# A change to a kernel

A Trainium2 kernel in raw Bass. Each change is traced through the code before it is run; then its result is given, and at the end why.

## The inputs

From the reference program:

~~~python
D_MODEL = 2048
BATCH = 1
SEQ = 512
DEPTH = 1
DEC_BATCH = 8
DEC_SEQ = 4
PAST_LEN = 1024
PAGE_SIZE = 128
HEAD_DIM = 128
N_HEADS = D_MODEL // HEAD_DIM
N_KV_HEADS = N_HEADS // 4
GROUP = N_HEADS // N_KV_HEADS
Q_DIM = N_HEADS * HEAD_DIM
KV_DIM = N_KV_HEADS * HEAD_DIM
QKV_DIM = Q_DIM + 2 * KV_DIM
D_FF = 4 * D_MODEL
N_MIXERS = 2
N_FOX_LAYERS = (DEPTH + 1) // 2
FOX_Q_BLOCK = 128
MOBA_BLOCK = 256
MOBA_TOPK = 3
MOBA_Q_BLOCK = 32
FGATE_BIAS = 3.0
RMS_EPS = 1e-6
F32 = jnp.float32
kernel_name = "fox_moba_hybrid_decode_step"
_drawn_inputs = setup_inputs
def setup_inputs(seed: int = 0) -> dict:
    key = jax.random.key(seed)
    ks = jax.random.split(key, 20)
    n_pages = PAST_LEN // PAGE_SIZE
    n_used = DEC_BATCH * n_pages
    n_pool = n_used + n_used // 4
    nrm = jax.random.normal
    x_prompt = nrm(ks[0], (BATCH, SEQ, D_MODEL), F32)
    x_sample = nrm(ks[1], (DEC_BATCH, DEC_SEQ, D_MODEL), F32)
    cache_k = nrm(ks[2], (DEPTH, n_pool, PAGE_SIZE, N_KV_HEADS, HEAD_DIM), F32)
    cache_v = nrm(ks[3], (DEPTH, n_pool, PAGE_SIZE, N_KV_HEADS, HEAD_DIM), F32)
    cache_logf = jax.nn.log_sigmoid(FGATE_BIAS + nrm(ks[4], (N_FOX_LAYERS, n_pool, PAGE_SIZE, N_HEADS), F32))
    page_table = jax.random.permutation(ks[5], n_pool)[:n_used].reshape(DEC_BATCH, n_pages).astype(jnp.int32)
    attn_norm = 1.0 + 0.02 * nrm(ks[6], (DEPTH, D_MODEL), F32)
    w_qkv = nrm(ks[7], (DEPTH, D_MODEL, QKV_DIM), F32) * D_MODEL ** -0.5
    q_norm = 1.0 + 0.02 * nrm(ks[8], (DEPTH, HEAD_DIM), F32)
    k_norm = 1.0 + 0.02 * nrm(ks[9], (DEPTH, HEAD_DIM), F32)
    w_fgate = nrm(ks[10], (N_FOX_LAYERS, D_MODEL, N_HEADS), F32) * D_MODEL ** -0.5
    b_fgate = FGATE_BIAS + 0.1 * nrm(ks[11], (N_FOX_LAYERS, N_HEADS), F32)
    w_o = nrm(ks[12], (DEPTH, Q_DIM, D_MODEL), F32) * Q_DIM ** -0.5
    mlp_norm = 1.0 + 0.02 * nrm(ks[13], (DEPTH, D_MODEL), F32)
    w_up = nrm(ks[14], (DEPTH, D_MODEL, D_FF), F32) * D_MODEL ** -0.5
    w_down = nrm(ks[15], (DEPTH, D_FF, D_MODEL), F32) * D_FF ** -0.5
    return {"x_prompt": x_prompt, "x_sample": x_sample, "cache_k": cache_k, "cache_v": cache_v,
            "cache_logf": cache_logf, "page_table": page_table, "attn_norm": attn_norm, "w_qkv": w_qkv,
            "q_norm": q_norm, "k_norm": k_norm, "w_fgate": w_fgate, "b_fgate": b_fgate, "w_o": w_o,
            "mlp_norm": mlp_norm, "w_up": w_up, "w_down": w_down}
def setup_inputs(seed=0):
    import zlib
    import numpy as np
    out = dict(_drawn_inputs(seed))
    spreads = {}
    factors = {'attn_norm': 2.779, 'q_norm': 8.0, 'mlp_norm': 3.134}
    for name, (base, spread) in spreads.items():
        noise = np.random.default_rng([zlib.crc32(name.encode()), seed]).standard_normal(out[name].shape)
        drawn = base * np.exp(spread * noise) if base else spread * noise
        out[name] = __import__('jax').numpy.asarray(drawn.astype(out[name].dtype))
    for name, factor in factors.items():
        out[name] = (out[name] * factor).astype(out[name].dtype)
    return out
~~~

## The kernel

This version passes the check below. Parts that the changes do not touch are left out, as marked.

~~~python
from contextlib import ExitStack
import concourse.bass as bass
from concourse import mybir
F32 = mybir.dt.float32
F32R = mybir.dt.float32r
I32 = mybir.dt.int32
ACT = mybir.ActivationFunctionType
ALU = mybir.AluOpType
AX = mybir.AxisListType
P = 128
BIG = 1.0e30
def fox_layer(nc, x_prompt, x_sample, cache_k, cache_v, cache_logf, page_table, attn_norm, w_qkv, q_norm,
              k_norm, w_fgate, b_fgate, w_o, mlp_norm, w_up, w_down,
              y_prompt, y_sample, nk_prompt, nv_prompt, nf_prompt, nk_sample, nv_sample, nf_sample):
    _, SEQ, D = x_prompt.shape
    NB, DS, _ = x_sample.shape
    _, NPOOL, PAGE, NKV, HD = cache_k.shape
    NH = cache_logf.shape[3]
# ... lines 19 to 21 left out
    NS = NB * DS
    T = SEQ + NS
    HALF = T // 2
    QT = SEQ // P
    TT = QT + 1
    KC = D // P
    UC = 8
    FB = UC
    NBLK = DFF // P // FB
    KVC = NKV * HD
# ... lines 32 to 34 left out
    R = 32
    RQ = GRP * DS
    assert PAGE == P and HD == P and SEQ == 4 * P and HALF * 4 <= 2048 and NPG == 8 and KC == 2 * UC
    assert NH == 16 and GRP == 4 and NB == 8 and NKV * R == P and NPG * NH == P
    with ExitStack() as ctx:
# ... lines 40 to 43 left out
        def at(name, shape, dt, offset=None):
            n = 4
            for s in shape[1:]:
                n *= s
            if offset is None:
                offset = top[0]
                top[0] += -(-n // 64) * 64
            return nc.alloc_sbuf_tensor_at(name, shape, dt, offset=offset), offset, offset + n
        xT, _, _ = at("xT", [P, KC, T], F32)
        act_hi, act_at, _ = at("act_hi", [P, KC, T], F32R)
        act_lo, _, act_end = at("act_lo", [P, KC, T], F32R)
        kq, kq_at, _ = at("kq", [P, NKV + NH, T], F32)
        vT, vT_at, _ = at("vT", [P, NKV, T], F32)
        w_raw, _, _ = at("w_raw", [P, 4, UC, P], F32)
        w_hi, _, _ = at("w_hi", [P, 2, UC, P], F32R)
        w_lo, _, _ = at("w_lo", [P, 2, UC, P], F32R)
        tmp_a, tmp_a_at, _ = at("tmp_a", [P, 2, T], F32)
        tmp_b, tmp_b_at, _ = at("tmp_b", [P, 2, T], F32)
        tmp_c, tmp_c_at, _ = at("tmp_c", [P, 2, T], F32)
        ident, _, _ = at("ident", [P, P], F32)
        ones, _, _ = at("ones", [P, P], F32)
        tri, _, _ = at("tri", [P, P], F32)
        earlier, _, _ = at("earlier", [P, P], F32)
        causal, _, _ = at("causal", [P, P], F32)
        expand, _, _ = at("expand", [NH, P], F32)
        own, _, _ = at("own", [P, NB, NB], F32)
        tok_sel, _, _ = at("tok_sel", [P, DS], F32)
        tok_mask, _, _ = at("tok_mask", [P, DS], F32)
        eps_t, _, _ = at("eps_t", [P, 1], F32)
        g_attn, _, _ = at("g_attn", [P, KC], F32)
        g_mlp, _, _ = at("g_mlp", [P, KC], F32)
        g_kq, _, _ = at("g_kq", [P, NKV + NH], F32)
        g_qk1, _, _ = at("g_qk1", [P, 2], F32)
        bf, _, _ = at("bf", [NH, 1], F32)
        pages, _, _ = at("pages", [1, NB * NPG], I32)
        tokc, _, _ = at("tokc", [P, TT + QT, NH], F32)
        nmax, _, _ = at("nmax", [P, 2, QT], F32)
        rsum, _, _ = at("rsum", [P, 2, QT], F32)
        rinv, _, _ = at("rinv", [P, 2, QT], F32)
        pg_off, _, _ = at("pg_off", [P, NB], F32)
        new_sum, _, _ = at("new_sum", [P, NB, DS], F32)
        new_key, _, _ = at("new_key", [P, NB, DS], F32)
        new_q, _, _ = at("new_q", [P, NB], F32)
        s_ckn, _, _ = at("s_ckn", [P, 2, DS], F32)
        s_cq, _, _ = at("s_cq", [P, 2, 1], F32)
        s_nmax, _, _ = at("s_nmax", [P, 2, 1], F32)
        s_nbias, _, _ = at("s_nbias", [P, 2, 1], F32)
        s_rsum, _, _ = at("s_rsum", [P, 2, 1], F32)
        s_rinv, _, _ = at("s_rinv", [P, 2, 1], F32)
        p_new, _, _ = at("p_new", [P, NS], F32)
        p_newT, _, _ = at("p_newT", [NS, P], F32)
        s_outr, _, _ = at("s_outr", [P, P], F32)
        k_pack, _, _ = at("k_pack", [P, 2, NKV, DS], F32)
        q_pack, _, end = at("q_pack", [P, 2, NKV, R], F32)
        assert end <= nc.sbuf_usable_end, (end, nc.sbuf_usable_end)
        x_tok, _, e = at("x_tok", [P, TT, D], F32, act_at)
        assert e <= act_end
        u_hi, _, e = at("u_hi", [P, FB, T], F32R, kq_at)
        u_lo, _, e = at("u_lo", [P, FB, T], F32R, e)
        fz, _, _ = at("fz", [NH, 2, T], F32, tmp_a_at)
        fe, _, _ = at("fe", [NH, 2, T], F32, tmp_b_at)
        lfT, _, o = at("lfT", [NH, T], F32, tmp_c_at)
# ... lines 106 to 113 stand in the diff
        q_st, _, o = at("q_st", [P, 2, SEQ], F32, o)
        v_st, _, o = at("v_st", [P, QT, P], F32, o)
        assert o <= act_end
        v_page, _, o = at("v_page", [P, 2, NPG, KVC], F32, scr)
        kcT, _, o = at("kcT", [P, 2, NKV, 4 * P], F32, o)
        sprob, _, o = at("sprob", [P, 2, PAST + NS], F32, o)
        assert o <= act_end
        k_page, _, o = at("k_page", [P, 4, KVC], F32, vT_at)
        assert o <= vT_at + 4 * NKV * T
        c_dec, _, o = at("c_dec", [P, 2, PAST], F32, tmp_a_at)
        assert o <= tmp_c_at
        spT, _, _ = at("spT", [P, NPG, P], F32, tmp_c_at)
        lf_page, _, _ = at("lf_page", [P, NB * NPG, NH], F32, kq_at + 4 * T * (NKV + NH - 4))
        c_pg, _, _ = at("c_pg", [P, NB, PAGE], F32, kq_at + 4 * T * (NKV + NH - 2))
        ps = ctx.enter_context(nc.psum_tensor("ps", [P, 8, 512], F32))
# ... lines 129 to 134 stand in the diff
            return ps[0:rows, 2 * slot:2 * slot + 2, 0:HALF]
        const_made = sem("const_made")
        const_loaded = sem("const_loaded")
        gains_made = sem("gains_made")
        sel_made = sem("sel_made")
        pages_loaded = sem("pages_loaded")
# ... lines 141 to 157 left out
        acc_free = [sem("acc_free0"), sem("acc_free1")]
# ... lines 159 to 162 left out
        c_stored = sem("c_stored")
# ... lines 164 to 166 left out
        head_done = sem("head_done")
        v_evac = sem("v_evac")
        lf_loaded = sem("lf_loaded")
        kv_turned = sem("kv_turned")
        vtok_made = sem("vtok_made")
        ktok_made = sem("ktok_made")
        kv_stored = sem("kv_stored")
# ... lines 174 to 181 left out
        c_loaded = [sem("c_loaded0"), sem("c_loaded1")]
# ... lines 183 to 185 left out
        max_made = sem("max_made")
# ... lines 187 to 228 left out
        U_V, U_K, U_Q, U_O, U_M = 2, 10, 18, 50, 82
        T_V, T_K, T_Q, T_O, T_M = 1, 5, 9, 25, 41
        BLK_U, BLK_T = 32, 24
        assert U_M + BLK_U * NBLK == 338
        w_f_v = w_fgate[0].rearrange("(k p) n -> p k n", p=P)
        w_qkv_v = w_qkv[0].rearrange("(k p) n -> p k n", p=P)
# ... lines 235 to 239 left out
        def _(sp):
            def load_unit(i, k, src):
                if not isinstance(i, int) or 4 * i + k >= 4:
                    sp.wait_ge(w_lo_made, 4 * i + (k - 3))
                sp.dma_start(w_raw[:, k % 4, :, 0:src.shape[2]], src).then_inc(w_loaded[k % 4], 16)
            def cols(view, half, col):
                return view[:, half * UC:(half + 1) * UC, col:col + P] if isinstance(col, int) else \
                    view[:, half * UC:(half + 1) * UC, bass.ds(col, P)]
            gw = D // 4
            for n in range(4):
                sp.dma_start(x_tok[:, 0:QT, n * gw:(n + 1) * gw],
                             x_prompt[0].rearrange("(t p) d -> p t d", p=P)[:, :, n * gw:(n + 1) * gw]
                             ).then_inc(x_loaded[n], 16)
# ... lines 253 to 268 stand in the diff
                for half in range(2):
                    u = U_V + 2 * n + half
                    load_unit(u // 4, u % 4, cols(w_qkv_v, half, D + KVC + n * P))
            for n in range(NKV):
                for half in range(2):
                    u = U_K + 2 * n + half
                    load_unit(u // 4, u % 4, cols(w_qkv_v, half, D + n * P))
                if n == 0:
                    sp.wait_ge(f_chain, 5)
                    sp.dma_start(c_rows, cT[:, 0:SEQ]).then_inc(c_stored, 16)
            with sp.Fori(0, NH // 2) as i:
                for k in range(4):
                    load_unit(i + (U_Q + k) // 4, (U_Q + k) % 4, cols(w_qkv_v, k % 2, i * (2 * P) + (k // 2) * P))
# ... lines 282 to 287 stand in the diff
            sp.wait_ge(vtok_made, 2 * NKV)
            sp.dma_start(nv_prompt[0, 0].rearrange("(t p) g d -> p t (g d)", p=P), v_tok[:, 0:QT, :]).then_inc(kv_stored, 16)
            sp.dma_start(nv_sample[0].rearrange("b i g d -> (b i) (g d)"), v_tok[0:NS, QT, :]).then_inc(kv_stored, 16)
# ... lines 291 to 304 stand in the diff
                    load_c_row(i, k)
            sp.wait_ge(pages_loaded, 16)
            kp = cache_k[0].rearrange("n p g d -> n p (g d)")
            vp = cache_v[0].rearrange("n p g d -> n p (g d)")
            def page_numbers(i, k, ps_):
                return [sp.value_load(pages[0:1, bass.ds((2 * i + k) * NPG + p, 1)] if not isinstance(i, int) else
                                      pages[0:1, (2 * i + k) * NPG + p:(2 * i + k) * NPG + p + 1],
                                      min_val=0, max_val=NPOOL - 1) for p in ps_]
            def load_v(k, p, reg):
                sp.dma_start(v_page[:, k, p, :], vp[bass.ds(reg, 1)].rearrange("o p f -> p (o f)")
                             ).then_inc(vpage_loaded[k], 16)
            def load_pages(i, k, late):
                regs = page_numbers(i, k, range(NPG))
                for p in range(NPG):
                    if not (isinstance(i, int) and 2 * i + k == 0 and p < 4):
                        sp.wait_ge(k_turned, (2 * i + k) * NPG + (p - 3))
                    sp.dma_start(k_page[:, p % 4, :], kp[bass.ds(regs[p], 1)].rearrange("o p f -> p (o f)")
# ... lines 322 to 326 left out
                    if p == 4 and isinstance(i, int) and 2 * i + k == 0:
                        sp.wait_ge(out_evac, NH)
# ... lines 329 to 364 left out
            for c in range(KC):
# ... lines 366 to 369 left out
                sp.dma_start(y_sample.rearrange("b i d -> (b i) d")[:, c * P:(c + 1) * P],
                             x_tok[0:NS, QT, c * P:(c + 1) * P]).then_inc(y_stored, 16)
            sp.wait_ge(y_stored, 32 * KC)
            sp.wait_ge(kv_stored, 64)
            sp.wait_ge(lf_stored, 32)
        @block.gpsimd
        def _(pool):
            nc.gpsimd.memset(ident[:], 0.0).then_inc(const_made, 1)
# ... lines 378 to 388 left out
            nc.gpsimd.affine_select(out=own[:], in_=ones[:, 0:NB * NB].rearrange("p (a b) -> p a b", a=NB),
                                    compare_op=ALU.is_equal, fill=0.0, base=0,
                                    pattern=[[1, NB], [-1, NB]], channel_multiplier=0).then_inc(const_made, 1)
            nc.gpsimd.affine_select(out=expand[:].rearrange("p (g h i) -> p g h i", g=NKV, i=DS),
                                    in_=ones[0:NH, :].rearrange("p (g h i) -> p g h i", g=NKV, i=DS),
# ... lines 394 to 402 left out
            for d in range(1, NPG):
                pool.wait_ge(const_made, n_const)
                nc.gpsimd.affine_select(out=earlier[:], in_=earlier[:], compare_op=ALU.not_equal, fill=1.0,
                                        base=d * NH, pattern=[[-1, P]], channel_multiplier=1
                                        ).then_inc(const_made, 1)
                n_const += 1
            pool.dma_start(pages[:], page_table.rearrange("(o b) n -> o (b n)", o=1)).then_inc(pages_loaded, 16)
# ... lines 410 to 416 stand in the diff
                            for p in range(NPG)]
                    for p in range(NPG):
                        pool.dma_start(lf_page[:, bass.ds(i * NPG + p, 1), :],
                                       cache_logf[0, bass.ds(regs[p], 1)].rearrange("o p h -> p o h")
                                       ).then_inc(lf_loaded, 16)
            def add_squares(c0):
                for c in range(3, KC, 2):
                    pool.wait_ge(sq_made, c0 + c + 1)
                    if c > 3:
                        pool.wait_ge(sq_added_pool, (c0 // KC) * 7 + (c - 3) // 2)
                    nc.gpsimd.tensor_tensor(tmp_c[:, 1, :], tmp_c[:, 1, :], tmp_b[:, 1, :], ALU.add
                                            ).then_inc(sq_added_pool, 1)
            def lo_of_chunks(n0):
                for c in range(1, KC, 2):
# ... lines 431 to 440 stand in the diff
                               ).then_inc(c_cached, 16)
# ... lines 442 to 448 stand in the diff
                                      if not isinstance(i, int) else kq[:, 4 * i + k + NKV, 0:SEQ]).then_inc(q_staged, 1)
                if later:
                    pool.wait_ge(max_made, 16 * i + 4 * (k - 1))
                pool.wait_ge(c_loaded[k % 2], 32 * i + 16 * (k // 2) + 16)
                nc.gpsimd.tensor_tensor(c_diag[:, k % 2], c_row[:, k % 2].rearrange("p (t s) -> p t s", s=P),
                                        causal[:].unsqueeze(1).to_broadcast([P, QT, P]), ALU.add
                                        ).then_inc(cdiag_made, 1)
                if k == 3:
                    if not isinstance(i, int) or i >= 1:
                        pool.wait_ge(pv_done, 4 * i)
                    nc.gpsimd.tensor_copy(v_st[:], v_tok[:, 0:QT, bass.ds(i * P, P)] if not isinstance(i, int)
                                          else v_tok[:, 0:QT, i * P:(i + 1) * P]).then_inc(v_staged, 1)
            for k in range(4):
                stage(0, k)
            with pool.Fori(1, NKV) as i:
# ... lines 464 to 467 left out
            def pack(i, k):
                c0 = SEQ + 2 * DS * i + DS * k
                if not isinstance(i, int):
                    pool.wait_ge(new_scored, 2 * i + (k - 1))
                src = kq[:, NKV:NKV + NH, c0:c0 + DS] if isinstance(i, int) else kq[:, NKV:NKV + NH, bass.ds(c0, DS)]
                nc.gpsimd.tensor_copy(q_pack[:, k, :, 0:RQ].rearrange("p g (h i) -> p g h i", i=DS),
                                      src.rearrange("p (g h) i -> p g h i", g=NKV))
                nc.gpsimd.tensor_copy(k_pack[:, k], kq[:, 0:NKV, c0:c0 + DS] if isinstance(i, int) else
                                      kq[:, 0:NKV, bass.ds(c0, DS)]).then_inc(q_packed, 1)
# ... lines 477 to 492 left out
        def _(act):
            def split(i, k):
# ... lines 495 to 497 left out
                nc.scalar.copy(w_hi[:, k % 2], w_raw[:, k % 4]).then_inc(w_hi_made, 1)
# ... lines 499 to 510 left out
            def hi_of_chunks(n0):
                for c in range(KC):
                    act.wait_ge(scaled, n0 + c + 1)
                    nc.scalar.copy(act_hi[:, c, :], tmp_a[:, c % 2, :]).then_inc(act_hi_made, 1)
# ... lines 515 to 522 left out
            nc.scalar.copy(halves(fz[:, 0, :]), acc(0, NH)).then_inc(acc_free[0], 1)
# ... lines 524 to 527 left out
            def v_tile(i, k):
# ... lines 529 to 533 left out
                nc.scalar.copy(halves(vT[:, 2 * i + k, :]), acc(t % 2)).then_inc(acc_free[t % 2], 1)
# ... lines 535 to 543 left out
            def kq_tile(i, k, u0, t0, m0):
                u, t, m = u0 + 2 * k, t0 + k, m0 + k
                first = isinstance(i, int) and m + 2 * i == 0
                split(i + (u + 2) // 4, (u + 2) % 4)
                if not first:
                    head_root(2 * i + m - 1)
                split(i + (u + 3) // 4, (u + 3) % 4)
                act.wait_ge(unit_used, 4 * i + u + 2)
                if not (isinstance(i, int) and m + 2 * i < 2):
                    act.wait_ge(head_done, 2 * i + m - 1)
                elif first:
                    act.wait_ge(f_chain, 5)
                nc.scalar.copy(halves(tmp_a[:, m % 2, :]), acc(t % 2))
                nc.scalar.activation(halves(tmp_b[:, m % 2, :]), acc(t % 2), ACT.Square).then_inc(acc_free[t % 2], 1)
            for i in range(NKV // 2):
                for k in range(2):
                    kq_tile(i, k, U_K, T_K, 0)
# ... lines 561 to 572 stand in the diff
                    act.wait_ge(score_done, 16 * i + 4 * k + t + 1)
                    if t == 0 and not isinstance(i, int):
                        act.wait_ge(p_turned, 4 * i + (k - 3))
                    bias = tokc[:, TT + t, bass.ds(4 * i + k, 1)] if not isinstance(i, int) else \
                        tokc[:, TT + t, 4 * i + k:4 * i + k + 1]
                    nc.scalar.activation(probs[:, k, t, 0:w], ps[:, t, 0:w], ACT.Identity, bias=bias, scale=SCALE
                                         ).then_inc(logit_made, 1)
            def exps(i, k):
                if not isinstance(i, int) or 4 * i + k >= 2:
                    act.wait_ge(rinv_made, 4 * i + (k - 1))
                for t in range(QT):
                    w = (t + 1) * P
                    act.wait_ge(max_made, 16 * i + 4 * k + t + 1)
# ... lines 586 to 588 left out
            def take_pT(i, k):
                act.wait_ge(p_turned, 4 * i + k + 1)
                if not isinstance(i, int) or 4 * i + k >= 2:
                    act.wait_ge(pv_done, 4 * i + (k - 1))
                nc.scalar.copy(pT[:, k % 2, 0:4 * P], ps[:, 4, :]).then_inc(pT_act, 1)
            def take_out(i, k):
                act.wait_ge(pv_done, 4 * i + k + 1)
# ... lines 596 to 605 stand in the diff
                    take_out(0, k - 3)
            with act.Fori(1, NKV) as i:
                for k in range(4):
                    logits(i, k)
# ... lines 610 to 617 left out
            def take_kT(i, k, p):
# ... lines 619 to 621 left out
                nc.scalar.copy(kcT[:, p // 4, :, (p % 4) * P:(p % 4 + 1) * P],
# ... lines 623 to 629 left out
            def take_spT(i, k):
# ... lines 631 to 633 left out
                nc.scalar.copy(spT[:].rearrange("p n r -> p (n r)"), psf[:, 5 * 512:7 * 512]).then_inc(spT_made, 1)
# ... lines 635 to 652 left out
            act.wait_ge(s_out, NB)
            for c in range(KC):
                nc.scalar.copy(act_hi[:, c, :], kq[:, NKV + c, :]).then_inc(mix_hi, 1)
            def o_tile(i, k, start):
# ... lines 657 to 659 left out
                act.wait_ge(acc_free[t % 2], i + t // 2 + 1)
                if not start:
                    (act.wait_ge(sq_added_dve, 6 + i) if k == 0 else act.wait_ge(sq_added_pool, 6 + i))
                src = xT[:, 2 * i + k, :] if isinstance(i, int) else \
# ... lines 664 to 673 left out
            def up_tile(j, i, k):
# ... lines 675 to 678 left out
                nc.scalar.activation(halves(tmp_a[:, k, :]), acc(t % 2), ACT.Relu).then_inc(acc_free[t % 2], 1)
# ... lines 680 to 704 left out
        def _(dve):
# ... lines 706 to 712 left out
            for c in range(KC + 1):
                if c < KC:
                    dve.wait_ge(x_turned, c + 1)
                    nc.vector.tensor_copy(xT[:, c, :], psf[:, 1024 * (c % 2):1024 * (c % 2) + T]).then_inc(xT_made, 1)
# ... lines 717 to 720 left out
            def scale_chunks(n, gain):
# ... lines 722 to 724 left out
                for c in range(KC):
# ... lines 726 to 730 left out
                    if c % 2 == 1:
                        dve.wait_ge(act_hi_made, KC * n + c)
# ... lines 733 to 750 left out
            dve.wait_ge(acc_free[0], 1)
# ... lines 752 to 779 left out
            nc.vector.tensor_copy(new_sum[:].rearrange("p b i -> p (b i)"), ps[:, 7, 0:NS]).then_inc(new_spread, 1)
# ... lines 781 to 785 left out
            nc.vector.tensor_tensor(new_sum[:], new_sum[:], tok_sel[:].unsqueeze(1).to_broadcast([P, NB, DS]),
# ... lines 787 to 793 left out
            def norm_head(m, s):
# ... lines 795 to 799 left out
                dst = kq[:, m, :] if isinstance(m, int) else kq[:, bass.ds(m, 1), :].rearrange("p o t -> p (o t)")
                gain = g_kq[:, m:m + 1] if isinstance(m, int) else g_kq[:, bass.ds(m, 1)]
                nc.vector.scalar_tensor_tensor(out=dst, in0=tmp_a[:, s, :], scalar=gain, in1=tmp_c[:, 1, :],
                                               op0=ALU.mult, op1=ALU.mult).then_inc(head_done, 1)
# ... lines 804 to 810 stand in the diff
                split(i + (u + 3) // 4, (u + 3) % 4)
            dve.wait_ge(gains_made, 3)
            dve.wait_ge(c_stored, 16)
# ... lines 814 to 819 stand in the diff
            nc.vector.tensor_copy(pg_off[:], ps[:, 6, 0:NB]).then_inc(csum_evac, 1)
# ... lines 821 to 839 stand in the diff
                    dve.wait_ge(logit_made, 16 * i + 4 * k + t + 1)
                    if t:
                        nc.vector.tensor_tensor(probs[:, k, t, 0:t * P], probs[:, k, t, 0:t * P],
                                                c_row[:, k % 2, 0:t * P], ALU.subtract)
                    ins = nc.vector.tensor_tensor(probs[:, k, t, t * P:(t + 1) * P], probs[:, k, t, t * P:(t + 1) * P],
                                                  c_diag[:, k % 2, t], ALU.subtract)
                    ins.then_inc(bias_sub, 1)
                    dve.wait_ge(bias_sub, 16 * i + 4 * k + t + 1)
                    nc.vector.tensor_reduce(nmax[:, k % 2, t:t + 1], probs[:, k, t, 0:(t + 1) * P], AX.X, ALU.max,
                                            negate=True).then_inc(max_made, 1)
            def normalise(i, k):
# ... lines 851 to 853 left out
                for t in range(QT):
                    w = (t + 1) * P
                    ins = nc.vector.tensor_scalar(probs[:, k, t, 0:w], probs[:, k, t, 0:w],
                                                  rinv[:, k % 2, t:t + 1], None, ALU.mult)
                ins.then_inc(normed, 1)
            def take_pT(i, k):
                dve.wait_ge(p_turned, 4 * i + k + 1)
# ... lines 861 to 871 stand in the diff
                for k in range(4):
                    bias_and_max(i, k)
                    normalise(*((i, k - 1) if k >= 1 else (i - 1, 3)))
# ... lines 875 to 884 left out
            def s_logits(i, k):
                b = 2 * i + k
                sl = (lambda t, n: t[:, b, :] if n else t[:, b:b + 1]) if isinstance(i, int) else \
                    (lambda t, n: t[:, bass.ds(b, 1), :].rearrange("p o i -> p (o i)") if n else t[:, bass.ds(b, 1)])
# ... lines 889 to 906 left out
            def s_spread(i, k):
                dve.wait_ge(s_exp, 2 * i + k + 1)
                b = 2 * i + k
                row = own[:, b, :] if isinstance(i, int) else own[:, bass.ds(b, 1), :].rearrange("p o b -> p (o b)")
                nc.vector.tensor_tensor(p_new[:].rearrange("p (b i) -> p b i", i=DS),
                                        sprob[:, k, PAST:PAST + DS].unsqueeze(1).to_broadcast([P, NB, DS]),
                                        row.unsqueeze(2).to_broadcast([P, NB, DS]), ALU.mult).then_inc(s_pnew, 1)
                nc.vector.reciprocal(s_rinv[:, k], s_rsum[:, k])
            def take_new(i, k):
                dve.wait_ge(s_turned, 2 * i + k + 1)
                nc.vector.tensor_copy(p_newT[:], ps[0:NS, 7, P:2 * P]).then_inc(p_newT_made, 1)
# ... lines 918 to 920 left out
            def s_output(i, k):
# ... lines 922 to 924 left out
                src = ps[:, 7, 2 * P:3 * P].rearrange("p (g r) -> p g r", g=NKV)[:, :, 0:RQ]
                nc.vector.tensor_copy(dst.rearrange("p (g h) i -> p g h i", g=NKV),
                                      src.rearrange("p g (h i) -> p g h i", i=DS)).then_inc(s_out, 1)
# ... lines 928 to 963 left out
            def o_tile(i, k, start):
# ... lines 965 to 970 left out
                nc.vector.tensor_tensor(halves(dst), halves(dst), acc(t % 2), ALU.add).then_inc(acc_free[t % 2], 1)
                if k == 0 and not start:
                    dve.wait_ge(sq_made, KC + 2 * i + k + 1)
# ... lines 974 to 981 left out
            def up_tile(j, i, k):
# ... lines 983 to 986 left out
                dve.wait_ge(acc_free[t % 2], j * (BLK_T // 2) + i + (t // 2 + 1))
# ... lines 988 to 996 left out
            def down_tile(j, i, k, ahead=True):
# ... lines 998 to 1003 left out
                nc.vector.tensor_tensor(halves(dst), halves(dst), acc(t % 2), ALU.add).then_inc(acc_free[t % 2], 1)
# ... lines 1005 to 1015 left out
            for c in range(KC):
                dve.wait_ge(y_turned, c + 1)
                nc.vector.tensor_copy(x_tok[0:NS, QT, c * P:(c + 1) * P],
                                      psf[0:NS, 1024 * (c % 4) + SEQ:1024 * (c % 4) + SEQ + P]).then_inc(y_evac_dve, 1)
        @block.tensor
        def _(pe):
            token_tiles = [(t * P, P) for t in range(QT)] + [(SEQ, NS)]
            pe.wait_ge(const_made, 5)
            for c in range(KC):
# ... lines 1025 to 1028 left out
                for t, (t0, n) in enumerate(token_tiles):
                    o = 1024 * (c % 2) + t0
                    ins = pe.transpose(psf[:, o:o + n], x_tok[0:n, t, c * P:(c + 1) * P], ident[0:n, 0:n])
                ins.then_inc(x_turned, 1)
            def column_sums(srcs, out, signal):
                for a in range(2):
                    for n, src in enumerate(srcs):
                        ins = pe.matmul(out[:, a, :], ones[:], src[:, a * HALF:(a + 1) * HALF],
                                        start=n == 0, stop=n == len(srcs) - 1)
                ins.then_inc(signal, 1)
            def unit(i, k, out, hi, lo, first, last, chunk_waits=None):
                pe.wait_ge(w_lo_made, 4 * i + k + 1)
                s = k % 2
                for c in range(UC):
# ... lines 1043 to 1048 left out
                    for a in range(2):
                        h = hi(c)[:, a * HALF:(a + 1) * HALF]
                        ins = pe.matmul(out[:, a, :], w_lo[:, s, c, :], h, start=False, stop=last and c == UC - 1)
                ins.then_inc(unit_used, 1)
                return ins
            def model_tile(i, u, t, waits=None, between=None, wait_acc=True):
                if wait_acc:
                    pe.wait_ge(acc_free[t % 2], i + t // 2)
                out = acc(t % 2)
                for half in range(2):
                    uu = u + half
                    unit(i + uu // 4, uu % 4, out, lambda c: act_hi[:, half * UC + c, :],
                         lambda c: act_lo[:, half * UC + c, :], half == 0, half == 1,
                         None if waits is None else (lambda c: waits(half * UC + c)))
# ... lines 1063 to 1073 left out
            def turn_gates():
# ... lines 1075 to 1077 left out
                for n in range(TT + QT):
                    t0, w = token_tiles[n] if n < TT else token_tiles[n - TT]
                    src = (lfT if n < TT else cT)[:, t0:t0 + w]
                    pe.transpose(ps[0:w, 6, n * NH:(n + 1) * NH], src, ident[0:NH, 0:NH])
                pe.matmul(ps[:, 7, 0:NS], expand[:], cT[:, SEQ:T], start=True, stop=True).then_inc(f_turned, 1)
# ... lines 1083 to 1086 left out
            def head_sums(i, m):
                t, s = T_K + m, m % 2
                pe.wait_ge(acc_free[t % 2], i + t // 2 + 1)
                if not (isinstance(i, int) and 2 * i + m == 0):
                    pe.wait_ge(head_std, 2 * i + m)
                column_sums([tmp_b[:, s, :]], acc(2), head_ssq)
            def kq_tile(i, k, u0, t0, m0):
                u, t, m = u0 + 2 * k, t0 + k, m0 + k
                first = isinstance(i, int) and m + 2 * i == 0
                model_tile(i, u, t, between=None if first else (lambda: head_sums(i, m - 1)))
# ... lines 1097 to 1102 stand in the diff
                ins = pe.matmul(psf[:, 3072 + b * PAGE:3072 + (b + 1) * PAGE],
                                lf_page[:, b * NPG:(b + 1) * NPG, :].rearrange("p n h -> p (n h)"), tri[:],
                                start=True, stop=True)
# ... lines 1106 to 1124 stand in the diff
            def scores(i, k):
                pe.wait_ge(q_staged, 4 * i + k + 1)
                if not (isinstance(i, int) and 4 * i + k == 0):
                    pe.wait_ge(logit_made, 16 * i + 4 * k)
                for t in range(QT):
                    w = (t + 1) * P
                    keys = kq[:, i, 0:w] if isinstance(i, int) else kq[:, bass.ds(i, 1), 0:w].rearrange("p o s -> p (o s)")
                    pe.matmul(ps[:, t, 0:w], q_st[:, k % 2, t * P:(t + 1) * P], keys, start=True, stop=True
                              ).then_inc(score_done, 1)
            PT_AT = [0, 4 * P, 8 * P, 7 * P]
            def turn_probs(i, k):
# ... lines 1136 to 1139 left out
                for j in range(QT):
                    for t in range(j, QT):
                        o = 4 * 512 + PT_AT[j] + (t - j) * P
                        ins = pe.transpose(psf[:, o:o + P], probs[:, k, t, j * P:(j + 1) * P], ident[:])
                ins.then_inc(p_turned, 1)
            def values(i, k):
# ... lines 1146 to 1150 left out
                for j in range(QT):
                    w = (QT - j) * P
                    ins = pe.matmul(ps[:, 7, j * P:SEQ], v_st[:, j, :], pT[:, k % 2, PT_AT[j]:PT_AT[j] + w],
                                    start=j == 0, stop=j == QT - 1, skip_group_check=True)
                ins.then_inc(pv_done, 1)
# ... lines 1156 to 1171 left out
            pe.wait_ge(out_evac, NH)
            def turn_page(i, k, p):
# ... lines 1174 to 1177 left out
                for g in range(NKV):
                    ins = pe.transpose(ps[:, p % 2, g * P:(g + 1) * P], k_page[:, p % 4, g * P:(g + 1) * P], ident[:])
                ins.then_inc(k_turned, 1)
            def score_half(i, k, half):
# ... lines 1182 to 1188 left out
                for g in range(NKV):
                    ins = pe.matmul(psf[g * R:(g + 1) * R, o:o + 512], q_pack[:, k, g, :], kcT[:, half, g, :],
                                    start=True, stop=True)
                ins.then_inc(half_scored, 1)
            def score_new(i, k):
                for g in range(NKV):
                    ins = pe.matmul(psf[g * R:(g + 1) * R, 2048:2048 + DS], q_pack[:, k, g, :], k_pack[:, k, g, :],
                                    start=True, stop=True)
                ins.then_inc(new_scored, 1)
            def turn_sprob(i, k):
# ... lines 1199 to 1204 left out
                pe.transpose(ps[0:NS, 7, P:2 * P], p_new[:], ident[:]).then_inc(s_turned, 1)
            def s_values(i, k):
# ... lines 1207 to 1213 left out
                for g in range(NKV):
                    ins = pe.matmul(ps[g * R:(g + 1) * R, 7, 0:P], p_newT[:, g * R:(g + 1) * R],
                                    v_tok[0:NS, QT, g * P:(g + 1) * P], start=False, stop=True)
                ins.then_inc(s_pv, 1)
            def turn_out(i, k):
                pe.wait_ge(s_scaled, 2 * i + k + 1)
                pe.transpose(ps[:, 7, 2 * P:3 * P], s_outr[:], ident[:]).then_inc(s_outT, 1)
# ... lines 1221 to 1258 left out
            def up_tiles(j, i, waits=None):
                for k in range(2):
                    u, t = U_M + 2 * k, T_M + k
                    pe.wait_ge(acc_free[t % 2], j * (BLK_T // 2) + i + t // 2)
                    for half in range(2):
                        uu = u + half
                        unit(j * (BLK_U // 4) + i + uu // 4, uu % 4, acc(t % 2),
                             lambda c: act_hi[:, half * UC + c, :], lambda c: act_lo[:, half * UC + c, :],
                             half == 0, half == 1,
                             None if waits is None or k else (lambda c: waits(half * UC + c)))
            def down_tiles(j, i, waits=None):
                for k in range(4):
                    u, t = U_M + 2 * FB + k, T_M + FB + k
                    pe.wait_ge(acc_free[t % 2], j * (BLK_T // 2) + 2 * i + t // 2)
                    unit(j * (BLK_U // 4) + i + u // 4, u % 4, acc(t % 2), lambda c: u_hi[:, c, :],
                         lambda c: u_lo[:, c, :], True, True, waits if k == 0 else None)
            def mlp_block(j, first_waits=None):
                if first_waits is not None:
                    up_tiles(j, 0, first_waits)
                with pe.Fori(1 if first_waits is not None else 0, FB // 2) as i:
# ... lines 1279 to 1285 left out
            pe.wait_ge(acc_free[0], (T_M + NBLK * BLK_T) // 2 + 1)
            pe.wait_ge(acc_free[1], (T_M + NBLK * BLK_T) // 2)
            for c in range(KC):
# ... lines 1289 to 1294 left out
                pe.transpose(psf[0:NS, o + SEQ:o + SEQ + P], xT[:, c, SEQ:T], ident[:]).then_inc(y_turned, 1)
# ... lines 1296 to 1309 left out
    depth, _, _, nkv, hd = inputs["cache_k"].shape
    nfox, _, _, nh = inputs["cache_logf"].shape
# ... lines 1312 to 1318 left out
~~~

## The check

Each version is built for the chip and then run in the instruction-level simulator with its race detector on. The run must end, and the outputs must be finite and agree with the reference within bounds. A version can fail by a data race, a semaphore race, a deadlock, NaN or inf, wrong values, a read of memory that it has not written, or a refusal by the build. The simulator fills memory that was never written with NaN and refuses most reads of bytes that still belong to an earlier tile. The race detector takes semaphore waits and drains, with what follows from them, as order. Queue order serves between TensorE's matmuls and transposes, except in the row-tile case below; on another engine it does not order a compute instruction's write after an earlier compute instruction's read, whatever the distance. It also counts as data races, when nothing orders them, two engines on one PSUM bank and 32-partition quadrant, reads included; two matmuls from different row tiles of one tiling mode into one bank and quadrant; and two Pool instructions in which different Q7 cores both read or both write the same 16 partitions, the cores being counted from each operand's start partition. A wait on an engine's compute instruction covers its earlier compute instructions. Most reads of SBUF or PSUM bytes last written under another tensor's name are refused, padding included.

## Change 1, to the kernel above

~~~diff
--- before.py
+++ after.py
@@ -106,8 +106,8 @@
         cT, _, _ = at("cT", [NH, T], F32, o)
         v_tok, _, o = at("v_tok", [P, TT, KVC], F32, act_at)
         scr = o
-        k_tok, _, _ = at("k_tok", [P, TT, KVC], F32, scr)
         probs, _, o = at("probs", [P, 4, QT, SEQ], F32, scr)
+        k_tok, _, _ = at("k_tok", [P, TT, KVC], F32, o)
         pT, _, o = at("pT", [P, 2, 10 * P], F32, o)
         c_row, _, o = at("c_row", [P, 2, SEQ], F32, o)
         c_diag, _, o = at("c_diag", [P, 2, QT, P], F32, o)
@@ -129,6 +129,7 @@
         psf = ps[:, :, :].rearrange("p b n -> p (b n)")
         c_rows = nc.dram_tensor("c_rows", [NH, SEQ], F32).ap()
         c_cache = nc.dram_tensor("c_cache", [NB, NH, NPG, PAGE], F32).ap()
+        TURN_AT = [3072, 1024, 0]
         def halves(ap):
             return ap.rearrange("p (a n) -> p a n", a=2)
         def acc(slot, rows=P):
@@ -253,16 +254,16 @@
                 sp.dma_start(x_tok[0:NS, QT, n * gw:(n + 1) * gw],
                              x_sample.rearrange("b i d -> (b i) d")[:, n * gw:(n + 1) * gw]
                              ).then_inc(x_loaded[n], 16)
-            load_unit(0, 0, w_f_v[:, 0:UC, :])
-            load_unit(0, 1, w_f_v[:, UC:KC, :])
-            load_unit(0, 2, cols(w_qkv_v, 0, D + KVC))
-            load_unit(0, 3, cols(w_qkv_v, 1, D + KVC))
             with nc.allow_non_contiguous_dma(reason="small vectors, one element a partition"):
                 sp.dma_start(g_attn[:], attn_norm[0].rearrange("(c p) -> p c", p=P)).then_inc(const_loaded, 16)
                 sp.dma_start(g_mlp[:], mlp_norm[0].rearrange("(c p) -> p c", p=P)).then_inc(const_loaded, 16)
                 sp.dma_start(g_qk1[:, 0:1], k_norm.rearrange("o p -> p o")).then_inc(const_loaded, 16)
                 sp.dma_start(g_qk1[:, 1:2], q_norm.rearrange("o p -> p o")).then_inc(const_loaded, 16)
                 sp.dma_start(bf[:], b_fgate.rearrange("o h -> h o")).then_inc(const_loaded, 16)
+            load_unit(0, 0, w_f_v[:, 0:UC, :])
+            load_unit(0, 1, w_f_v[:, UC:KC, :])
+            load_unit(0, 2, cols(w_qkv_v, 0, D + KVC))
+            load_unit(0, 3, cols(w_qkv_v, 1, D + KVC))
             load_unit(1, 0, cols(w_qkv_v, 0, D + KVC + P))
             load_unit(1, 1, cols(w_qkv_v, 1, D + KVC + P))
             for n in range(2, NKV):
@@ -282,6 +283,16 @@
             for u in range(U_O, U_O + 4):
                 k = u - U_O
                 load_unit(u // 4, u % 4, cols(w_o_v, k % 2, (k // 2) * P))
+            sp.wait_ge(c_stored, 16)
+            sp.wait_ge(kv_turned, 1)
+            def load_c_row(i, k):
+                if not isinstance(i, int) or 4 * i + k >= 2:
+                    sp.wait_ge(max_made, 16 * i + 4 * (k - 1))
+                row = c_rows[bass.ds(4 * i + k, 1), :] if not isinstance(i, int) else c_rows[4 * i + k:4 * i + k + 1, :]
+                sp.dma_start(c_row[:, k % 2, :], row.rearrange("o s -> (o s)").partition_broadcast(P)
+                             ).then_inc(c_loaded[k % 2], 16)
+            for k in range(2):
+                load_c_row(0, k)
             sp.wait_ge(tokc_made, 1)
             sp.dma_start(nf_prompt[0, 0].rearrange("(t p) h -> p t h", p=P), tokc[:, 0:QT, :]).then_inc(lf_stored, 16)
             sp.dma_start(nf_sample[0].rearrange("b i h -> (b i) h"), tokc[0:NS, QT, :]).then_inc(lf_stored, 16)
@@ -291,14 +302,7 @@
             sp.wait_ge(ktok_made, 2 * NKV)
             sp.dma_start(nk_prompt[0, 0].rearrange("(t p) g d -> p t (g d)", p=P), k_tok[:, 0:QT, :]).then_inc(kv_stored, 16)
             sp.dma_start(nk_sample[0].rearrange("b i g d -> (b i) (g d)"), k_tok[0:NS, QT, :]).then_inc(kv_stored, 16)
-            sp.wait_ge(c_stored, 16)
-            def load_c_row(i, k):
-                if not isinstance(i, int) or 4 * i + k >= 2:
-                    sp.wait_ge(max_made, 16 * i + 4 * (k - 1))
-                row = c_rows[bass.ds(4 * i + k, 1), :] if not isinstance(i, int) else c_rows[4 * i + k:4 * i + k + 1, :]
-                sp.dma_start(c_row[:, k % 2, :], row.rearrange("o s -> (o s)").partition_broadcast(P)
-                             ).then_inc(c_loaded[k % 2], 16)
-            for k in range(4):
+            for k in range(2, 4):
                 load_c_row(0, k)
             with sp.Fori(1, NKV) as i:
                 for k in range(4):
@@ -410,7 +414,6 @@
             pool.wait_ge(const_loaded, 16 * 5)
             nc.gpsimd.tensor_copy(g_kq[:, 0:NKV], g_qk1[:, 0:1].to_broadcast([P, NKV])).then_inc(gains_made, 1)
             nc.gpsimd.tensor_copy(g_kq[:, NKV:NKV + NH], g_qk1[:, 1:2].to_broadcast([P, NH])).then_inc(gains_made, 1)
-            pool.wait_ge(pages_loaded, 16)
             def load_cached_gates(a, b):
                 with pool.Fori(a, b) as i:
                     regs = [pool.value_load(pages[0:1, bass.ds(i * NPG + p, 1)], min_val=0, max_val=NPOOL - 1)
@@ -431,10 +434,10 @@
                     pool.wait_ge(act_hi_made, n0 + c + 1)
                     nc.gpsimd.tensor_tensor(act_lo[:, c, :], tmp_a[:, 1, :], act_hi[:, c, :], ALU.subtract
                                             ).then_inc(act_lo_pool, 1)
-            load_cached_gates(0, 1)
             add_squares(0)
             lo_of_chunks(0)
-            load_cached_gates(1, NB)
+            pool.wait_ge(pages_loaded, 16)
+            load_cached_gates(0, NB)
             pool.wait_ge(csum_evac, 3)
             for p in range(NPG):
                 pool.dma_start(c_cache[:, :, p, :].rearrange("b h p -> h b p"), c_pg[p * NH:(p + 1) * NH]
@@ -442,7 +445,7 @@
             def stage(i, k):
                 later = not isinstance(i, int) or 4 * i + k >= 2
                 if not later and k == 0:
-                    pool.wait_ge(kv_stored, 64)
+                    pool.wait_ge(kv_turned, 1)
                 if later:
                     pool.wait_ge(score_done, 16 * i + 4 * (k - 1))
                 nc.gpsimd.tensor_copy(q_st[:, k % 2, :], kq[:, bass.ds(4 * i + (k + NKV), 1), 0:SEQ].rearrange("p o s -> p (o s)")
@@ -561,12 +564,14 @@
             with act.Fori(0, NH // 2) as i:
                 for k in range(2):
                     kq_tile(i, k, U_Q, T_Q, NKV)
+            for g in range(NKV):
+                act.wait_ge(kv_turned, g + 1)
+                o = TURN_AT[g % 3]
+                nc.scalar.copy(v_tok[:, 0:QT, g * P:(g + 1) * P],
+                               psf[:, o:o + SEQ].rearrange("p (t d) -> p t d", d=P)).then_inc(vtok_made, 1)
+                nc.scalar.copy(v_tok[0:NS, QT, g * P:(g + 1) * P], psf[0:NS, o + SEQ:o + SEQ + P]
+                               ).then_inc(vtok_made, 1)
             head_root(NKV + NH - 1)
-            for g in range(NKV):
-                act.wait_ge(kv_turned, 2 * g + 1)
-                nc.scalar.copy(v_tok[:, 0:QT, g * P:(g + 1) * P],
-                               psf[:, 0:SEQ].rearrange("p (t d) -> p t d", d=P)).then_inc(vtok_made, 1)
-                nc.scalar.copy(v_tok[0:NS, QT, g * P:(g + 1) * P], psf[0:NS, SEQ:SEQ + P]).then_inc(vtok_made, 1)
             def logits(i, k):
                 for t in range(QT):
                     w = (t + 1) * P
@@ -596,10 +601,11 @@
                 dst = kq[:, bass.ds(4 * i + (k + NKV), 1), 0:SEQ].rearrange("p o s -> p (o s)") \
                     if not isinstance(i, int) else kq[:, 4 * i + k + NKV, 0:SEQ]
                 nc.scalar.copy(dst, ps[:, 7, :]).then_inc(out_evac, 1)
-            act.wait_ge(kv_stored, 64)
             for k in range(4):
                 logits(0, k)
                 exps(0, k)
+                if k == 2:
+                    act.wait_ge(kv_stored, 64)
                 if k >= 2:
                     take_pT(0, k - 2)
                 if k >= 3:
@@ -804,7 +810,7 @@
             def kq_tile(i, k, u0, m0):
                 u, m = u0 + 2 * k, m0 + k
                 split(i + (u + 2) // 4, (u + 2) % 4)
-                if k == 1 and m0:
+                if k == 1 and m0 and not isinstance(i, int):
                     dve.wait_ge(c_cached, 16 * NPG)
                 if not (isinstance(i, int) and m + 2 * i == 0):
                     norm_head(2 * i + (m - 1), (m - 1) % 2)
@@ -814,6 +820,8 @@
             for i in range(NKV // 2):
                 for k in range(2):
                     kq_tile(i, k, U_K, 0)
+            for k in range(2):
+                kq_tile(0, k, U_Q, NKV)
             dve.wait_ge(csum_done, 1)
             nc.vector.tensor_copy(c_pg[:].rearrange("p b n -> p (b n)"), psf[:, 3072:4096]).then_inc(csum_evac, 1)
             dve.wait_ge(csum_done, 2)
@@ -821,19 +829,20 @@
             dve.wait_ge(csum_evac, 2)
             nc.vector.tensor_tensor(c_pg[:], c_pg[:], pg_off[:].unsqueeze(2).to_broadcast([P, NB, PAGE]), ALU.add
                                     ).then_inc(csum_evac, 1)
-            with dve.Fori(0, NH // 2) as i:
+            with dve.Fori(1, NH // 2) as i:
                 for k in range(2):
                     kq_tile(i, k, U_Q, NKV)
+            for g in range(NKV):
+                dve.wait_ge(kv_turned, NKV + g + 1)
+                o = TURN_AT[(NKV + g) % 3]
+                nc.vector.tensor_copy(k_tok[:, 0:QT, g * P:(g + 1) * P],
+                                      psf[:, o:o + SEQ].rearrange("p (t d) -> p t d", d=P)
+                                      ).then_inc(ktok_made, 1)
+                nc.vector.tensor_copy(k_tok[0:NS, QT, g * P:(g + 1) * P], psf[0:NS, o + SEQ:o + SEQ + P]
+                                      ).then_inc(ktok_made, 1)
             norm_head(NKV + NH - 1, 1)
             dve.wait_ge(head_done, NKV + NH)
             nc.vector.memset(c_dec[:], 0.0).then_inc(cdec_zeroed, 1)
-            for g in range(NKV):
-                dve.wait_ge(kv_turned, 2 * g + 2)
-                nc.vector.tensor_copy(k_tok[:, 0:QT, g * P:(g + 1) * P],
-                                      psf[:, 1024:1024 + SEQ].rearrange("p (t d) -> p t d", d=P)
-                                      ).then_inc(ktok_made, 1)
-                nc.vector.tensor_copy(k_tok[0:NS, QT, g * P:(g + 1) * P], psf[0:NS, 1024 + SEQ:1024 + SEQ + P]
-                                      ).then_inc(ktok_made, 1)
             def bias_and_max(i, k):
                 dve.wait_ge(cdiag_made, 4 * i + k + 1)
                 for t in range(QT):
@@ -861,11 +870,12 @@
                 if not isinstance(i, int) or 4 * i + k >= 2:
                     dve.wait_ge(pv_done, 4 * i + (k - 1))
                 nc.vector.tensor_copy(pT[:, k % 2, 4 * P:10 * P], psf[:, 5 * 512:5 * 512 + 6 * P]).then_inc(pT_dve, 1)
-            dve.wait_ge(kv_stored, 64)
             for k in range(4):
                 bias_and_max(0, k)
                 if k >= 1:
                     normalise(0, k - 1)
+                if k == 2:
+                    dve.wait_ge(kv_stored, 64)
                 if k >= 2:
                     take_pT(0, k - 2)
             with dve.Fori(1, NKV) as i:
@@ -1097,6 +1107,8 @@
             for i in range(NKV // 2):
                 for k in range(2):
                     kq_tile(i, k, U_K, T_K, 0)
+            for k in range(2):
+                kq_tile(0, k, U_Q, T_Q, NKV)
             pe.wait_ge(lf_loaded, 16 * NB * NPG)
             pe.wait_ge(new_spread, 1)
             for b in range(NB):
@@ -1106,19 +1118,23 @@
             ins.then_inc(csum_done, 1)
             pe.wait_ge(csum_evac, 1)
             pe.matmul(ps[:, 6, 0:NB], earlier[:], c_pg[:, :, PAGE - 1], start=True, stop=True).then_inc(csum_done, 1)
-            with pe.Fori(0, NH // 2) as i:
+            with pe.Fori(1, NH // 2) as i:
                 for k in range(2):
                     kq_tile(i, k, U_Q, T_Q, NKV)
-            head_sums(0, NKV + NH - 1)
-            pe.wait_ge(acc_free[0], T_O // 2)
-            pe.wait_ge(acc_free[1], T_O // 2)
-            for g in range(NKV):
-                for which, (src, made, off) in enumerate(((vT, vtok_made, 0), (kq, ktok_made, 1024))):
-                    if g:
-                        pe.wait_ge(made, 2 * g)
-                    for t, (t0, w) in enumerate(token_tiles):
-                        ins = pe.transpose(psf[0:w, off + t * P:off + (t + 1) * P], src[:, g, t0:t0 + w], ident[:])
-                    ins.then_inc(kv_turned, 1)
+            for n in range(2 * NKV):
+                if n in (1, 2):
+                    pe.wait_ge(acc_free[2 - n], T_O // 2)
+                elif n - 3 in range(NKV):
+                    pe.wait_ge(vtok_made, 2 * (n - 3) + 2)
+                elif n:
+                    pe.wait_ge(ktok_made, 2 * (n - 3 - NKV) + 2)
+                if n == NKV:
+                    head_sums(0, NKV + NH - 1)
+                src = vT if n < NKV else kq
+                for t, (t0, w) in enumerate(token_tiles):
+                    o = TURN_AT[n % 3] + t * P
+                    ins = pe.transpose(psf[0:w, o:o + P], src[:, n % NKV, t0:t0 + w], ident[:])
+                ins.then_inc(kv_turned, 1)
             pe.wait_ge(vtok_made, 2 * NKV)
             pe.wait_ge(ktok_made, 2 * NKV)
             pe.wait_ge(head_std, NKV + NH)
~~~

### Trace

1. The diff, hunk by hunk.
 - `k_tok` moves from `scr` to the end of `probs`.
 - `TURN_AT = [3072, 1024, 0]` names three PSUM turning slots: banks 6/7, 2/3 and 0/1.
 - SP issues the small constant loads before weight units 0 to 3.
 - SP loads c rows 0 and 1 early, behind `c_stored` 16 and `kv_turned` 1. Rows 2 and 3 stay after the `nk` stores.
 - Pool's `pages_loaded` wait moves later, and one `load_cached_gates(0, NB)` replaces two calls.
 - `stage(0,0)` waits on `kv_turned` 1 in place of `kv_stored` 64.
 - ACT evacuates V from `TURN_AT[g % 3]` before `head_root(19)`, and its `kv_stored` wait moves to k == 2.
 - DVE peels Q tiles i = 0 ahead of the csum work, evacuates K before `norm_head(19)`, and its `kv_stored` wait moves to k == 2.
 - PE peels the same tiles, then turns V0..V3 and K0..K3 over three slots, with `head_sums(0, 19)` at n == 4.

2. Layout from `act_at`, in bytes. `v_tok` is 5*512*4 = 10240, so `scr` = 10240. `probs` is 32768, ending at 43008. `k_tok` covers 43008 to 53248, and `pT` is 2*10*128*4 = 10240, the same range. `c_row` starts at 53248. `c_row`, `c_diag`, `q_st` and `v_st` end at 67584, below 2*34816 = 69632. Only `pT` shares bytes with `k_tok`.

3. Is `pT` written while `k_tok` is still being stored? The first `take_pT(0, 0)` on ACT and on DVE follows `wait_ge(kv_stored, 64)` at k == 2. Does that wait hang? All four kv stores are issued on SP before `load_c_row(0, 2)`. They need only `vtok_made` 8 and `ktok_made` 8, both raised before the score phase. No cycle.

4. Constant loads and gates. The five `const_loaded` DMAs carry no new dependency. `pages_loaded` 16 still precedes every `value_load`. `lf_loaded` reaches 8*8*16 = 1024, which equals `16 * NB * NPG`. `lf_page` covers 4096 bytes from kq index 16 and `c_pg` 4096 bytes from index 18.

5. Does a Q head overwrite those bytes before `c_cached`? The static peeled tiles run `norm_head(3)` and `norm_head(4)`. In the loop at i = 1, k = 0 runs `norm_head(5)`, and k = 1 waits for `c_cached` 128 first. Index 16 comes much later. Closed.

6. Does the peel deadlock? DVE's `kq_tile(0, 1)` splits units 22 and 23, whose slots were last used by units 20 and 21. PE runs those in its own peeled tile before waiting on `lf_loaded`. `head_sums(0, 4)` lies inside that tile, so `norm_head(4)` can proceed. DVE then meets `csum_done` 1, and PE's `csum_evac` 1 follows. Both sides moved alike.

7. Early overwrite of `act_hi`/`act_lo`. `c_row`, `q_st` and `v_tok` writes follow `kv_turned` 1. That increment is on the n = 0 transposes, after the last model tile in PE order, and a wait on it covers the earlier matmuls. Ordered.

8. Are the q heads ready for `stage(0, 0..3)`, which read kq 4 to 7? PE's last tile (i = 7, m = 5) runs `head_sums(7, 4)`, with t = 9 and a wait for `acc_free[1]` ≥ 7+4+1 = 12. The ACT increment there came after `head_done` ≥ 17. Heads 0 to 16 are finished. `v_st` at k = 3 needs `c_loaded[1]` 32, which SP issues after `vtok_made` 8. Both reads are ordered.

9. Slot for n = 0: banks 6/7. Their last reader was DVE's `pg_off` copy and the csum evacuation before it. DVE splits weights later in the loop, and PE waits on `w_lo_made` for them. Ordered before the turn.

10. Slot for n = 1: banks 2/3, `acc(1)`. The wait is `acc_free[1]` ≥ `T_O // 2` = 12. Odd tiles 1, 3, ..., 23 make 12 increments, so tile 23 is evacuated. Closed.

11. Slot for n = 2: banks 0/1, `acc(0)`. The wait is `acc_free[0]` ≥ 25 // 2 = 12. Even tiles are 0, 2, ..., 24, which is 13 tiles. Tile 0 increments once, at `nc.scalar.copy(halves(fz[:, 0, :]), acc(0, NH)).then_inc(acc_free[0], 1)`. Value 12 therefore means tile 22, not tile 24. Does the kernel's own counting agree? Its closing waits are `(T_M + NBLK * BLK_T) // 2 + 1` on `acc_free[0]` against no +1 on `acc_free[1]`: 233 tiles, 117 even and 116 odd. With 25 tiles the full even count is 13.

12. Does anything else order n = 2 after ACT's read of tile 24? The last `model_tile` (i = 7, t = 10) already waited for `acc_free[0]` ≥ 7+5 = 12 before writing tile 24, so the n = 2 wait adds nothing. The n = 0 turn has no wait, and n = 1's value 12 was already met in `head_sums(7, 4)`. In the old order `head_sums(0, NKV + NH - 1)` came first: t = 24, waiting for `acc_free[0]` ≥ 0+12+1 = 13. That wait now sits at n == 4, after n = 2. The ACT-dependent `vtok_made` 2 comes only at n = 3.

13. The two accesses: ACT's `nc.scalar.copy(halves(tmp_a[...]), acc(t % 2))` and Square read banks 0/1 for tile 24. PE's n = 2 transposes write `psf[..., 0:640]` in the same banks. Per the Trainium skill's PSUM page, two engines on one bank and quadrant need a semaphore guard. None remains, and overwritten partial results could also damage Q head 15.

14. Remaining turns. n = 3, 4, 5, 6 wait for `vtok_made` 2, 4, 6, 8 and n = 7 for `ktok_made` 2, each matching the reader of its slot three turns before. `head_sums` writes banks 4/5, apart from all slots. DVE reads n = 4..7 in the same modulo order. These hold.

15. Weighing. Layout, peel, gate loads and early staging close. The n = 2 turn is unordered against ACT's evacuation of tile 24 on every schedule, since the awaited value was met before that tile was computed. No deadlock or unwritten read precedes it. The forecast is that the race detector reports a PSUM data race between PE's transpose and ACT's read of `acc(0)`.

Verdict before the run: it fails with a data race (chance of passing: 4 in 100).

### Result

The version failed with a data race.

~~~text
PsumBankConflict: PSUM bank conflict (core 0): Activation READ(ps) and the earlier PE WRITE(ps) both use PSUM bank 0, partitions 0-31, and nothing orders them: the earlier instruction is PE instruction #2555 and engine Activation is only synchronized with PE instructions through #2541.
Prior Instruction I-5884 :  PE Matmult out=[dt.float32@ps_set+384:[[4096, 128], [1, 128]]] in=[dt.float32@ident_60_set:[[128, 128], [1, 128]], dt.float32@vT_53_set+1472:[[2176, 128], [1, 128]]] start_tensor_calc=True stop_tensor_calc=True is_transpose=True tile_size=(128, 128) tile_position=(0, 0) 
Current Instruction I-2076 : ACT TensorCopy wait:S[head_done]>=R[Activation_tmp_2042] out=[dt.float32@tmp_a_57_set+544:[[1088, 128], [1, 544]]] in=[dt.float32@ps_set:[[4096, 128], [512, 2], [1, 272]]] 
~~~

## Trying a fix

Steps 11 to 13 found this. The PE write `ps+384` from `vT+1472` is V2's fourth transpose, at n = 2. ACT's `tmp_a+544` copy reads tile 24. PE #2541 is 5 + 5 + 4 transposes before #2555, hence tile 24's last matmul. `acc_free[0]` must reach 13.

~~~diff
--- before.py
+++ after.py
@@ -1124,5 +1124,5 @@
             for n in range(2 * NKV):
                 if n in (1, 2):
-                    pe.wait_ge(acc_free[2 - n], T_O // 2)
+                    pe.wait_ge(acc_free[2 - n], T_O // 2 + n - 1)
                 elif n - 3 in range(NKV):
                     pe.wait_ge(vtok_made, 2 * (n - 3) + 2)
~~~

At n = 1 the count stays 12, all odd tiles. At n = 2 it becomes 13, which ACT's Square of tile 24 raises after both reads of banks 0/1. That ACT tile needs head 18's sums, issued inside PE's last model tile, and `head_done` 18, so no later PE work is awaited and no cycle forms. The remaining risk is a second race hidden behind this one in the early staging or the `k_tok` overlay; both recount as ordered. Chance of passing: 87 in 100.

The patched version passed the check.

The run confirms that 13 at n = 2 ends the fault and that the early staging and the `k_tok` overlay pass; the patched version was not run on a chip. The patch cures the fault with no surplus order. It gives up only the overlap of the n = 2 turn with ACT's reads of tile 24. Placing the sums of head 18 inside PE's last model tile rests on left-out lines of `model_tile` and `head_root`.

## Why change 1 failed

The deciding rule is in the Trainium skill's PSUM page: two engines on one bank and quadrant need a semaphore between them. A wait on `acc_free` supplies it only if its count includes the release of the tile still being read. In the kernel before, `head_sums(0, NKV + NH - 1)` ran ahead of every turn and carried the wait for 13. By that page a chip could be harmed too, by a collision error or wrong data, and transposes landing before ACT's reads replace part of tile 24, from which head 19 in `kq` is made.

The trace in hindsight. The forecast was right, and for the real cause. Steps 11 and 12 decided it, and step 13 named the pair in the message.

Step 2 is false in "Only `pT` shares bytes with `k_tok`". `v_page` ends at 10240 + 32768 = 43008, and `kcT` takes 16384 bytes from there to 59392, over all of `k_tok`'s 43008 to 53248. It is written only in the later sample phase, after ACT's `kv_stored` 64 wait. `act_lo`, from 34816 to 69632, covers all of `k_tok` too; DVE's first write of `k_tok` waits for `kv_turned` 5, which PE raises after tile 24, the last model tile before the turns that reads `act_lo`.

Step 3 is false in "They need only `vtok_made` 8 and `ktok_made` 8". SP also waits for `c_stored` 16, `kv_turned` 1 and `tokc_made` 1 before it issues the four stores. The patched version keeps these waits and ends, so they close no cycle.

Step 9 rests on left-out lines, the increments of `w_lo_made`. The patched version keeps the layout, the peeled tiles and the early staging, so the check found no fault in them.

To carry over. When a block that writes a PSUM slot moves ahead of a call that carried its own wait, count the releases of each slot parity separately: with an odd number of tiles, `T_O // 2` covers the odd slot and leaves the even slot's last tile unreleased.
